# A change to a kernel

A Trainium2 kernel in raw Bass for eight cores. Each change is traced through the code before it is run; then its result is given, and at the end why.

## The inputs

From the reference program:

~~~python
D_MODEL = 2048
BATCH = 2
SEQ = 4096
DEPTH = 1
HEAD_DIM = 128
N_HEADS_DIL = 8
D_DIL = N_HEADS_DIL * HEAD_DIM
DIL_PATTERNS = ((128, 1), (512, 4), (2048, 16))
BLOCK = 128
N_GROUPS_SG = 4
SG_CHUNK = 128
SG_GROUP_DIM = 128
D_SG = N_GROUPS_SG * SG_GROUP_DIM
N_HEADS_MEM = 4
D_MEM_ATTN = N_HEADS_MEM * HEAD_DIM
N_MEM = 256
D_MIX = D_DIL + D_SG + D_MEM_ATTN
D_IN_PROJ = 3 * D_DIL + 2 * D_SG + D_MEM_ATTN
N_BUCKETS = 32
MAX_DISTANCE = 2048
D_FF = -(-(8 * D_MODEL) // (3 * 256)) * 256
DEEPNORM_ALPHA = (2 * DEPTH) ** 0.25
DEEPNORM_BETA = (8 * DEPTH) ** -0.25
LN_EPS = 1e-5
kernel_name = "hybrid_dilated_sgmlp_memxattn_deepnorm_block"
def setup_inputs(seed: int = 0) -> dict:
    key = jax.random.key(seed)
    ks = jax.random.split(key, 20)
    n = jax.random.normal
    f32 = jnp.float32
    return {
        "x": n(ks[0], (BATCH, SEQ, D_MODEL), f32),
        "mem": n(ks[1], (BATCH, N_MEM, D_MODEL), f32),
        "w_in": n(ks[2], (DEPTH, D_MODEL, D_IN_PROJ), f32) * D_MODEL ** -0.5,
        "rel_bias": n(ks[3], (N_BUCKETS, N_HEADS_DIL), f32) * 0.5,
        "sg_ln_g": 1.0 + 0.02 * n(ks[4], (DEPTH, D_SG), f32),
        "sg_ln_b": 0.02 * n(ks[5], (DEPTH, D_SG), f32),
        "w_spatial": n(ks[6], (DEPTH, N_GROUPS_SG, SG_CHUNK, SG_CHUNK), f32) * SG_CHUNK ** -0.5,
        "b_spatial": 1.0 + 0.02 * n(ks[7], (DEPTH, N_GROUPS_SG, SG_CHUNK), f32),
        "w_mem_kv": n(ks[8], (DEPTH, D_MODEL, 2 * D_MEM_ATTN), f32) * D_MODEL ** -0.5,
        "w_out": n(ks[9], (DEPTH, D_MIX, D_MODEL), f32) * (D_MIX ** -0.5 * DEEPNORM_BETA),
        "ln1_g": 1.0 + 0.02 * n(ks[10], (DEPTH, D_MODEL), f32),
        "ln1_b": 0.02 * n(ks[11], (DEPTH, D_MODEL), f32),
        "w_gate": n(ks[12], (DEPTH, D_MODEL, D_FF), f32) * D_MODEL ** -0.5,
        "w_up": n(ks[13], (DEPTH, D_MODEL, D_FF), f32) * D_MODEL ** -0.5,
        "w_down": n(ks[14], (DEPTH, D_FF, D_MODEL), f32) * (D_FF ** -0.5 * DEEPNORM_BETA),
        "ln2_g": 1.0 + 0.02 * n(ks[15], (DEPTH, D_MODEL), f32),
        "ln2_b": 0.02 * n(ks[16], (DEPTH, D_MODEL), f32),
    }
~~~

## The kernel

This version passes the check below. Parts that the changes do not touch are left out, as marked.

~~~python
import contextlib
import math
import numpy as np
import concourse.bass as bass
import concourse.mybir as mybir
from concourse.bass_utils import run_bass_kernel_spmd
F32 = mybir.dt.float32
BF16 = mybir.dt.bfloat16
AF = mybir.ActivationFunctionType
ALU = mybir.AluOpType
K = 1024
NF = 44
ALPHA = float(2.0 ** 0.25)
SCALE = float(128.0 ** -0.5)
LN_EPS = 1e-5
TZROW = 128 * 385 + 128
SBUF_BASE = 16512
GROW = 384
VOWN, VR1H, VR4H, V16A = 0, 1, 2, 3
NVST = 12
KS = [range(0, 1), range(1, 2)] + [range(2 * i, 2 * i + 2) for i in range(1, 8)]
KA = list(range(8, 16)) + list(range(7))
KB = KA + [7]
MEM_OF = {0: [0, 1], 1: [2], 2: [3], 3: [4], 4: [5], 5: [6], 6: [7], 7: []}
GU_ORDER = [(0, 0), (1, 0), (0, 1), (1, 1)] + [(f, tb) for f in range(2, NF) for tb in range(2)]
OWN_T = list(range(16, 24))
HALO_T = list(range(15, -1, -1))
V_ORDER = [(p, t) for p in range(4) for t in OWN_T] + [(p, t) for p in range(4) for t in HALO_T]
V_SEQ = {pt: n for n, pt in enumerate(V_ORDER)}
def head_units(h):
    units = [("r1", i) for i in range(4)] + [("r4", i) for i in range(4)] + [("r16", i) for i in range(4)]
    for j, i in enumerate(MEM_OF[h]):
        units.insert(6 + 4 * j, ("mem", i))
    return units
def feed_plan(sizes, n):
    left, pos, plan = sum(sizes), 0, []
    ends = [sum(sizes[:g + 1]) for g in range(len(sizes))]
    for i in range(n):
        q = -(-left // (2 * (n - i)))
        slots = []
        for _ in range(2):
            m = min(q, left)
            slots.append((m, [g for g, e in enumerate(ends) if pos < e <= pos + m]))
            pos, left = pos + m, left - m
        plan.append(slots)
    return plan
# ... lines 47 to 66 left out
def cols(t, start, step, n):
    return t[:, start:start + step * (n - 1) + 1:step]
def build_program():
    nc = bass.Bass("TRN2", target_bir_lowering=False)
    def din(name, shape):
        return nc.dram_tensor(name, shape, F32, kind="ExternalInput")
# ... lines 73 to 97 left out
    d_out = nc.dram_tensor("out", [1024, 2048], F32, kind="ExternalOutput")
    d_g = nc.dram_tensor("gtab", [1, 24 * GROW], F32)
    d_tz = nc.dram_tensor("tz", [1, 24 * TZROW], F32)
    d_vd = nc.dram_tensor("vd", [4, 3072 * 256], BF16)
    d_x1 = nc.dram_tensor("x1d", [1024, 2048], F32)
    def bcast_rows(handle, n):
        return bass.AP(handle, 0, [[0, 128], [1, n]])
    def piece(handle, i):
        return handle.ap()[i].rearrange("p (k c) -> p k c", c=256)
    def A(name, shape, dt, off):
        return nc.alloc_sbuf_tensor_at(name, shape, dt, offset=SBUF_BASE + int(off))
# ... lines 109 to 113 left out
    def headset(b, off):
        return dict(QT=A(f"QT{b}", [128, 1024], BF16, off), Q16=A(f"QS{b}", [128, 16, 64], BF16, off + 2 * K),
                    KN=A(f"KN{b}", [128, 1536], BF16, off + 4 * K), KH=A(f"KH{b}", [128, 16, 128], BF16, off + 7 * K),
                    KO=A(f"KO{b}", [128, 16, 64], BF16, off + 11 * K))
# ... lines 118 to 153 left out
    woc = [A(f"woc{c}", [128, 16, 512], BF16, 16 * c * K) for c in range(4)]
    x1T = A("x1T", [128, 16, 1024], BF16, 64 * K)
    xc0 = A("xc0", [128, 8, 512], F32, 128 * K)
    xr_off = [160 * K, 166 * K, 172 * K]
    xr = [A(f"xr{i}", [128, 1536], F32, xr_off[i]) for i in range(3)]
    ln1b = A("ln1b", [128, 2048], F32, 144 * K)
    xb = [A("xb0", [128, 2048], BF16, 152 * K), A("xb1", [128, 2048], BF16, 156 * K)]
    stats_c = A("stats_c", [128, 8, 4, 6], F32, 204 * K)
    mv_c = A("mv_c", [128, 8, 4], F32, 204 * K + 768)
    ln1g = A("ln1g", [128, 2048], F32, 196 * K)
    gu = [A("gu0", [128, 16, 256], BF16, 188 * K), A("gu1", [128, 16, 256], BF16, 180 * K),
          A("gu2", [128, 16, 256], BF16, 172 * K)]
    hTa = A("hTa", [128, 32, 1024], BF16, 0)
    hTb = A("hTb", [128, 12, 1024], BF16, 96 * K)
    sgt = [A("sgt0", [128, 512], F32, 196 * K), A("sgt1", [128, 512], F32, 198 * K)]
    wdb = [A("wdA", [128, NF, 256], BF16, 128 * K), A("wdB", [128, NF, 256], BF16, 150 * K)]
    Y0 = A("Y0", [128, 8, 256], F32, 120 * K)
    Y1 = A("Y1", [128, 4, 8, 256], F32, 64 * K)
    Y5 = A("Y5", [128, 3, 8, 256], F32, 172 * K)
    ln2g = A("ln2g", [128, 2048], F32, 128 * K)
    ln2b = A("ln2b", [128, 2048], F32, 136 * K)
    stats_d = A("stats_d", [128, 8, 8, 6], F32, 200 * K)
    mv_d = A("mv_d", [128, 8, 4], F32, 202 * K)
    def hT_ap(f, cs):
        return hTa[:, f, cs] if f < 32 else hTb[:, f - 32, cs]
    def Yt(c):
        return Y0[:, :, :] if c == 0 else Y1[:, c - 1, :, :] if c < 5 else Y5[:, c - 5, :, :]
    def xtile(k, t):
        if t < 16:
            return xTh[:, t // 4, k, (t % 4) * 128:(t % 4 + 1) * 128]
        return xTo[:, k, (t - 16) * 128:(t - 15) * 128]
    st_of, pt_of, st_prev, pt_prev = unit_buffers()
    qk_plan = {h: feed_plan([16] * 8, len(head_units(h))) for h in range(7)}
    wo_plan = feed_plan([15] * 8, 12)
    def qk_names(h):
        own = [("q", h, 0), ("q", h, 1), ("ko", h, 0), ("ko", h, 1)]
        halo = [("kh", h, 3), ("kh", h, 2), ("kh", h, 1), ("kh", h, 0)]
        return halo + own if h == 7 else own + halo
    def by_dve(name):
        if name[0] == "v":
            return V_SEQ[name[1:]] % 2 == 0
        if name[0] == "km":
            return name[1] % 2 == 0
        if name[0] == "vm":
            return name[2] % 2 == 0
        return name[0] in ("ko", "kh") and name[2] in ((0,) if name[0] == "ko" else (3, 1))
    with contextlib.ExitStack() as st:
        psf = [st.enter_context(nc.psum_tensor(f"psf{i}", [128, 512], F32)) for i in range(8)]
        def sem(name):
            return st.enter_context(nc.semaphore(name))
        full = [sem(f"full{b}") for b in range(8)]
        free = [sem(f"free{b}") for b in range(8)]
        p0_in = [sem(f"p0_in{s}") for s in range(9)]
        ring_in = [sem(f"ring_in{i}") for i in range(4)]
        xth_in = [sem(f"xth_in{i}") for i in range(4)]
        c0_in, c1_in, ln1g_in, ln1b_in, ln2_in = sem("c0_in"), sem("c1_in"), sem("ln1g_in"), sem("ln1b_in"), sem("ln2_in")
        mem_in, kvs_in = sem("mem_in"), [sem("kvs_in0"), sem("kvs_in1")]
        g_out, tz_out = sem("g_out"), sem("tz_out")
        vst_out = [sem(f"vst_out{i}") for i in range(NVST)]
        v1_in, v4_in, v16_in = sem("v1_in"), sem("v4_in"), sem("v16_in")
        t1_in, t4_in, t16_in = sem("t1_in"), sem("t4_in"), sem("t16_in")
        wo_in = [sem(f"wo_in{c}") for c in range(4)]
        xc0_in, xr_in = sem("xc0_in"), [sem(f"xr_in{i}") for i in range(3)]
        x1_out = [sem(f"x1_out{t}") for t in range(8)]
        gu_in, wd_in = [sem(f"gu_in{i}") for i in range(3)], [sem("wd_in0"), sem("wd_in1")]
        y_in, out_done = [sem(f"y_in{c}") for c in range(8)], sem("out_done")
        consts = sem("consts")
        sg_var, sg_std, vln_ready, mixed = sem("sg_var"), sem("sg_std"), sem("vln_ready"), sem("mixed")
        t16o_set = sem("t16o_set")
        p_ready = [sem(f"p_ready{i}") for i in range(4)]
        rdm_ready, rden, normed = sem("rdm_ready"), sem("rden"), sem("normed")
        ln1_var, ln1_std, x1_piece, xb_piece = sem("ln1_var"), sem("ln1_std"), sem("x1_piece"), sem("xb_piece")
        ln2_var, ln2_std, y_piece = sem("ln2_var"), sem("ln2_std"), sem("y_piece")
        dve_step, act_step = sem("dve_step"), sem("act_step")
        PS = {}
        def bank(name):
            return psf[PS[name][0]]
        def wait_full(e, name):
            e.wait_ge(full[PS[name][0]], PS[name][1])
        def wait_free(e, name):
            e.wait_ge(free[PS[name][0]], PS[name][1])
        p_nth, p_n = {}, [0] * 4
        for h in range(8):
            for u in head_units(h):
# ... lines 238 to 241 left out
        with nc.Block() as block:
            @block.tensor
            def _(e):
                def begin(name):
                    n = len(PS)
                    PS[name] = (n % 8, n // 8 + 1)
                    if n >= 8:
                        e.wait_ge(free[n % 8], n // 8)
                    return psf[n % 8]
                GT = [(g, tb) for g in range(4) for tb in range(2)]
                for g, tb in GT:
                    begin(("u", g, tb))
                for s in range(9):
# ... lines 255 to 260 left out
                    else:
                        for g, tb in GT:
# ... lines 263 to 265 left out
                            ins.then_inc(full[PS["u", g, tb][0]], 1)
                def group(name, lhs, rhs, width=512, n=16):
                    ps = begin(name)
                    for k in range(n):
                        ins = e.matmul(ps[:, 0:width], lhsT=lhs(k), rhs=rhs(k), start=(k == 0), stop=(k == n - 1))
                    ins.then_inc(full[PS[name][0]], 1)
# ... lines 272 to 281 left out
                def v_group(p, t):
                    group(("v", p, t), lambda k: xtile(k, t), lambda k: ring[p][:, k, :], 256)
                def mix_group(i):
                    g, half = i // 2, i % 2
                    pv = begin(("mix", i))[:, :].rearrange("p (c i) -> p c i", i=128)
                    e.wait_ge(vln_ready, 4 * half + 4)
                    for ch in range(4):
                        ins = e.matmul(pv[:, ch, :], lhsT=vln[:, 4 * half + ch, g * 128:(g + 1) * 128], rhs=wsTm[:, g, :],
                                       start=True, stop=True)
                    ins.then_inc(full[PS["mix", i][0]], 1)
# ... lines 292 to 299 left out
                def halo_values(p):
                    for t in HALO_T:
                        if p == 0 and t % 4 == 3:
                            e.wait_ge(xth_in[t // 4], 32)
                        v_group(p, t)
                def qm_groups(heads, slot, loads):
                    e.wait_ge(ring_in[slot], 16 * loads)
                    for h in heads:
                        for tb in range(2):
                            group(("qm", h, tb), lambda k: ring[slot][:, k, (h % 2) * 128:(h % 2 + 1) * 128],
                                  lambda k: xTo[:, k, tb * 512:(tb + 1) * 512])
# ... lines 311 to 325 left out
                def qk_feed(h):
                    e.wait_ge(ring_in[h % 2], 16 * (h // 2 + (2 if h % 2 == 0 else 3)))
                    sl = ring[h % 2]
                    for name in qk_names(h):
                        c0 = 0 if name[0] == "q" else 128
                        ps = begin(name)
                        for k in range(16):
                            rhs = xTh[:, name[2], k, :] if name[0] == "kh" else xTo[:, k, name[2] * 512:(name[2] + 1) * 512]
                            ins = e.matmul(ps[:, :], lhsT=sl[:, k, c0:c0 + 128], rhs=rhs, start=(k == 0), stop=(k == 15))
                            if k == 15:
                                ins.then_inc(full[PS[name][0]], 1)
                            yield
# ... lines 338 to 351 left out
                def scores(h, kind, i):
                    H = hs[h % 2]
# ... lines 354 to 463 left out
                def wo_mm(c, t, ps, j):
                    k = KB[j]
                    ins = e.matmul(ps[:, :], lhsT=ocatT[:, k, t * 128:(t + 1) * 128], rhs=woc[c][:, k, :],
                                   start=(j == 0), stop=(j == 15))
                    if j == 15:
                        ins.then_inc(full[PS["wo", t, c][0]], 1)
                def transposes(t):
                    e.wait_ge(xb_piece, 3 * t + 3)
                    for half in range(2):
                        pb = begin(("tr", t, half))[:, :].bitcast(BF16)
                        for kk in range(8):
                            k = half * 8 + kk
                            ins = e.transpose(out=pb[:, kk * 128:(kk + 1) * 128], in_=xb[t % 2][:, k * 128:(k + 1) * 128],
                                              identity=identb[:, :])
                        ins.then_inc(full[PS["tr", t, half][0]], 1)
                def wo_c0(t):
                    ps = begin(("wo0b", t))
                    e.matmul(ps[:, :], lhsT=ocatT[:, 7, t * 128:(t + 1) * 128], rhs=woc[0][:, 7, :],
                             start=True, stop=True).then_inc(full[PS["wo0b", t][0]], 1)
# ... lines 483 to 501 left out
                        if t == 0:
                            wo_mm(c, 0, held[c], 15)
                        else:
                            ps = begin(("wo", t, c))
                            for j in range(16):
                                wo_mm(c, t, ps, j)
                transposes(6)
                for n, (f, tb) in enumerate(GU_ORDER):
                    if tb == 0:
                        e.wait_ge(gu_in[f % 3], 16 * (f // 3 + 1))
                    if f == 0:
                        for t in range(4 * tb, 4 * tb + 4):
                            wait_free(e, ("tr", t, 1))
                    w = gu[f % 3]
                    group(("gate", f, tb), lambda k: w[:, k, 0:128], lambda k: x1T[:, k, tb * 512:(tb + 1) * 512])
                    if n == 1:
                        transposes(7)
                    group(("up", f, tb), lambda k: w[:, k, 128:256], lambda k: x1T[:, k, tb * 512:(tb + 1) * 512])
                for c in range(8):
                    e.wait_ge(wd_in[c % 2], 64 * (c // 2 + 1))
                    for t in range(8):
                        if c == 0 and t % 4 == 0:
                            wait_free(e, ("up", NF - 1, t // 4))
                        group(("dn", c, t), lambda k: hT_ap(k, slice(t * 128, (t + 1) * 128)), lambda k: wdb[c % 2][:, k, :], 256, NF)
            @block.scalar
            def _(e):
                steps = 0
                for g in range(4):
                    for tb in range(2):
                        name = ("u", g, tb)
                        wait_full(e, name)
                        e.activation(out=uT[:, g, tb * 512:(tb + 1) * 512], in_=bank(name)[:, :],
                                     func=AF.Gelu_apprx_tanh).then_inc(free[PS[name][0]], 1)
                for pi in range(2):
                    for t in range(8):
                        name = ("vg", pi, t)
                        wait_full(e, name)
                        e.activation(out=vg[:, t, pi * 256:(pi + 1) * 256], in_=bank(name)[:, 0:256],
                                     func=AF.Gelu_apprx_tanh).then_inc(free[PS[name][0]], 1)
                def v_evac(p, t):
                    n = V_SEQ[p, t]
                    if n % 2 == 0:
                        return
                    name = ("v", p, t)
                    wait_full(e, name)
                    if n >= NVST:
                        e.wait_ge(vst_out[n % NVST], 16 * (n // NVST))
                    e.copy(out=vst[n % NVST][:, :], in_=bank(name)[:, 0:256]).then_inc(free[PS[name][0]], 1)
                for p in range(4):
                    for j, t in enumerate(OWN_T):
                        v_evac(p, t)
                        if p < 2 and j % 2 == 1:
                            c = 4 * p + j // 2
                            e.wait_ge(sg_var, c + 1)
                            e.sqrt(out=mv_b[:, c, 2:3], in_=mv_b[:, c, 2:3]).then_inc(sg_std, 1)
                def qm_evacs(heads):
                    for h in heads:
                        for tb in range(2):
                            name = ("qm", h, tb)
                            wait_full(e, name)
                            e.mul(out=ocatT[:, 12 + h, tb * 512:(tb + 1) * 512], in_=bank(name)[:, :],
                                  mul=SCALE).then_inc(free[PS[name][0]], 1)
                for t in HALO_T:
                    v_evac(0, t)
                for h in (1, 3):
                    name = ("km", h)
                    wait_full(e, name)
                    e.copy(out=KmT[:, h, :], in_=bank(name)[:, 0:256]).then_inc(free[PS[name][0]], 1)
                for t in HALO_T:
                    v_evac(1, t)
# ... lines 572 to 574 left out
                for pi in range(2):
                    name = ("vm", pi, 1)
                    wait_full(e, name)
                    e.copy(out=Vm[:, 1, pi * 256:(pi + 1) * 256], in_=bank(name)[:, 0:256]).then_inc(free[PS[name][0]], 1)
                for t in HALO_T:
                    v_evac(2, t)
# ... lines 581 to 584 left out
                def qk_evac(name):
# ... lines 586 to 588 left out
                    H = hs[h % 2]
# ... lines 590 to 598 left out
                    else:
                        ins = e.copy(out=H["KH"][:, :, 32 * tb:32 * tb + 32], in_=by_16)
                    ins.then_inc(free[PS[name][0]], 1)
                def free_probabilities(key):
                    for was in pt_prev[key]:
                        if was is not None:
                            wait_full(e, ("mn", was[2]) if was[1] == "mem" else ("pv",) + was)
                def exps(h, kind, i):
                    key = (h, kind, i)
                    free_probabilities(key)
                    if kind == "mem":
                        for m in range(2):
                            name = ("ms", i, m)
                            wait_full(e, name)
                            e.activation(out=pTt[pt_of[key][m]][:, :], in_=bank(name)[:, :],
                                         func=AF.Exp).then_inc(free[PS[name][0]], 1)
                        return
                    s = pt_of[key][0]
# ... lines 617 to 621 left out
                def weighted_evac(h, kind, i):
                    if kind == "mem":
                        wait_full(e, ("md", i))
                        if i >= 1:
                            wait_free(e, ("mn", i - 1))
                        e.activation(out=rdm[:, :], in_=bank(("md", i))[:, :], func=AF.Ln).then_inc(free[PS["md", i][0]], 1)
                        wait_free(e, ("md", i))
                        e.activation(out=rdm[:, :], in_=rdm[:, :], func=AF.Exp, scale=-1.0).then_inc(rdm_ready, 1)
                    elif kind == "r1" and i % 2 == 1:
# ... lines 631 to 634 left out
                        e.copy(out=acc[:, :, 256 * i:256 * i + 256],
                               in_=bank(name)[:, :].rearrange("p (a q) -> p a q", a=2)).then_inc(free[PS[name][0]], 1)
                for name in qk_names(0):
                    qk_evac(name)
# ... lines 639 to 656 left out
                def ln1_copies(t):
                    if t >= 2:
                        wait_full(e, ("tr", t - 2, 1))
                    for i, (cs, src) in enumerate(((slice(0, 512), xc0[:, t, :]), (slice(512, 1280), xr[t % 3][:, 0:768]),
                                                   (slice(1280, 2048), xr[t % 3][:, 768:1536]))):
                        e.wait_ge(x1_piece, 3 * t + i + 1)
                        e.copy(out=xb[t % 2][:, cs], in_=src).then_inc(xb_piece, 1)
                def transposed(t):
                    for half in range(2):
                        name = ("tr", t, half)
                        wait_full(e, name)
                        e.copy(out=x1T[:, half * 8:half * 8 + 8, t * 128:(t + 1) * 128],
                               in_=bank(name)[:, :].bitcast(BF16).rearrange("p (k d) -> p k d", d=128)).then_inc(free[PS[name][0]], 1)
                for t in range(8):
                    if t >= 2:
# ... lines 672 to 679 left out
                for n, (f, tb) in enumerate(GU_ORDER):
                    name = ("gate", f, tb)
                    wait_full(e, name)
                    if f >= 1:
                        wait_free(e, ("up", f - 1, tb))
                    e.activation(out=sgt[tb][:, :], in_=bank(name)[:, :], func=AF.Silu).then_inc(free[PS[name][0]], 1)
                    if n == 1:
                        transposed(7)
                for t in range(8):
                    e.wait_ge(ln2_var, t + 1)
                    e.sqrt(out=mv_d[:, t, 2:3], in_=mv_d[:, t, 2:3]).then_inc(ln2_std, 1)
            @block.vector
            def _(e):
                steps = 0
                e.memset(relx[32:33, :], -30000.0).then_inc(dve_step, 1)
                steps += 1
                e.wait_ge(c0_in, 64)
                e.tensor_copy(out=identb[:, :], in_=identf[:, :]).then_inc(consts, 1)
                e.tensor_copy(out=vones[:, :, :], in_=validf[:, :].unsqueeze(2).broadcast_to([128, 4, 128])).then_inc(consts, 1)
                e.wait_ge(dve_step, steps)
                e.tensor_copy(out=relrep[:, :, :], in_=relx[:, :].unsqueeze(1).broadcast_to([33, 16, 8])).then_inc(consts, 1)
                e.wait_ge(c1_in, 80)
                e.tensor_tensor(out=wsTm[:, :, :], in0=wsTf[:, :, :], in1=trilf[:, :].unsqueeze(1).broadcast_to([128, 4, 128]),
                                op=ALU.mult).then_inc(consts, 1)
                for r in range(3):
                    name = ("rel", r)
                    wait_full(e, name)
                    e.tensor_copy(out=gsb[:, r, :], in_=bank(name)[:, 0:384]).then_inc(free[PS[name][0]], 1)
                def v_evac(p, t):
                    n = V_SEQ[p, t]
                    if n % 2 == 1:
                        return
                    name = ("v", p, t)
                    wait_full(e, name)
                    if n >= NVST:
                        e.wait_ge(vst_out[n % NVST], 16 * (n // NVST))
                    e.tensor_copy(out=vst[n % NVST][:, :], in_=bank(name)[:, 0:256]).then_inc(free[PS[name][0]], 1)
                for p in range(4):
                    for j, t in enumerate(OWN_T):
                        v_evac(p, t)
                        if p < 2 and j % 2 == 1:
# ... lines 721 to 723 left out
                            wait_free(e, ("vg", 1, c))
                            e.bn_stats(out=stats_b[:, c, :], in_=vg[:, c, :]).then_inc(dve_step, 1)
                            steps += 1
                            e.wait_ge(dve_step, steps)
                            e.bn_aggr(out=mv[:, 0:2], in_=stats_b[:, c, :]).then_inc(dve_step, 1)
                            steps += 1
                            e.wait_ge(dve_step, steps)
                            e.tensor_scalar_add(out=mv[:, 2:3], in0=mv[:, 1:2], scalar1=LN_EPS).then_inc(sg_var, 1)
                            e.wait_ge(sg_std, c + 1)
                            e.reciprocal(out=mv[:, 2:3], in_=mv[:, 2:3]).then_inc(dve_step, 1)
                            steps += 1
                            e.wait_ge(dve_step, steps)
                            e.scalar_tensor_tensor(out=vg[:, c, :], in0=vg[:, c, :], scalar=mv[:, 0:1], in1=sgg[:, :],
                                                   op0=ALU.subtract, op1=ALU.mult).then_inc(dve_step, 1)
                            steps += 1
                            e.wait_ge(dve_step, steps)
                            e.scalar_tensor_tensor(out=vln[:, c, :], in0=vg[:, c, :], scalar=mv[:, 2:3], in1=sgb[:, :],
                                                   op0=ALU.mult, op1=ALU.add).then_inc(vln_ready, 1)
                        if p >= 2 and j % 2 == 1:
                            i = 2 * (j // 2) + (p - 2)
# ... lines 744 to 749 left out
                            e.tensor_tensor(out=tmpA[:, :, :], in0=bank(name)[:, :].rearrange("p (c i) -> p c i", i=128),
                                            in1=bsbc[:, g, :].unsqueeze(1).broadcast_to([128, 4, 128]),
                                            op=ALU.add).then_inc(free[PS[name][0]], 1)
                            wait_free(e, name)
                            wait_free(e, ("u", g, half))
                            e.tensor_tensor(out=ocatT[:, 8 + g, half * 512:(half + 1) * 512],
                                            in0=tmpA[:, :, :].rearrange("p c i -> p (c i)"),
                                            in1=uT[:, g, half * 512:(half + 1) * 512], op=ALU.mult).then_inc(mixed, 1)
                for t in HALO_T:
                    v_evac(0, t)
                for h in (0, 2):
                    name = ("km", h)
                    wait_full(e, name)
                    e.tensor_copy(out=KmT[:, h, :], in_=bank(name)[:, 0:256]).then_inc(free[PS[name][0]], 1)
                for t in HALO_T:
                    v_evac(1, t)
                for pi in range(2):
                    name = ("vm", pi, 0)
                    wait_full(e, name)
                    e.tensor_copy(out=Vm[:, 0, pi * 256:(pi + 1) * 256], in_=bank(name)[:, 0:256]).then_inc(free[PS[name][0]], 1)
                for p in (2, 3):
                    for t in HALO_T:
# ... lines 772 to 774 left out
                def qk_evac(name):
# ... lines 776 to 778 left out
                    H = hs[h % 2]
# ... lines 780 to 785 left out
                    else:
                        if tb == 3:
                            e.tensor_copy(out=H["KN"][:, 0:512], in_=ps[:, :])
                        ins = e.tensor_copy(out=H["KH"][:, :, 32 * tb:32 * tb + 32], in_=by_16)
                    ins.then_inc(free[PS[name][0]], 1)
                def add_bias(h, kind, i):
                    if kind == "mem":
# ... lines 793 to 817 left out
                    else:
                        T = T1 if kind == "r1" else T4
                        ins = e.tensor_tensor(out=s[:, :].rearrange("p (b j) -> p b j", b=2),
                                              in0=ps[:, :].rearrange("p (b j) -> p b j", b=2),
                                              in1=T[:, :].unsqueeze(1).broadcast_to([128, 2, 256]), op=ALU.add)
                    ins.then_inc(free[PS[name][0]], 1)
                def weighted_evac(h, kind, i):
                    if kind == "mem":
# ... lines 826 to 829 left out
                        e.tensor_tensor(out=ocatT[:, 12 + hm, tb * 512:(tb + 1) * 512], in0=bank(name)[:, :], in1=rdm[:, :],
                                        op=ALU.mult).then_inc(free[PS[name][0]], 1)
                        return
                    name = ("pv", h, kind, i)
# ... lines 834 to 849 left out
                    else:
# ... lines 851 to 854 left out
                        ins = e.tensor_tensor(out=to, in0=ps[:, :].rearrange("p (a c i) -> p a c i", a=2, i=64), in1=to, op=ALU.add)
                    ins.then_inc(free[PS[name][0]], 1)
                def head_norm(h):
                    e.wait_ge(rden, h + 1)
                    e.tensor_tensor(out=ocatT[:, h, :], in0=acc[:, 0, :], in1=acc[:, 1, :], op=ALU.mult).then_inc(normed, 1)
                def wo0_evac(t):
                    name = ("wo0", t)
                    wait_full(e, name)
                    if t == 0:
                        e.wait_ge(xc0_in, 16)
                    e.scalar_tensor_tensor(out=xc0[:, t, :], in0=xc0[:, t, :], scalar=ALPHA, in1=bank(name)[:, :],
                                           op0=ALU.mult, op1=ALU.add).then_inc(free[PS[name][0]], 1)
                for name in qk_names(0):
                    qk_evac(name)
# ... lines 869 to 888 left out
                def wo0b_evac(t):
                    name = ("wo0b", t)
                    wait_full(e, name)
                    wait_free(e, ("wo0", t))
                    e.tensor_tensor(out=xc0[:, t, :], in0=bank(name)[:, :], in1=xc0[:, t, :],
                                    op=ALU.add).then_inc(free[PS[name][0]], 1)
                    wait_free(e, name)
                    e.bn_stats(out=stats_c[:, t, 0, :], in_=xc0[:, t, :])
                def wo_evac(t, c):
                    name = ("wo", t, c)
                    wait_full(e, name)
                    if c == 1:
                        e.wait_ge(xr_in[t % 3], 16 * (t // 3 + 1))
                    ap = xr[t % 3][:, (c - 1) * 512:c * 512]
                    e.scalar_tensor_tensor(out=ap, in0=ap, scalar=ALPHA, in1=bank(name)[:, :], op0=ALU.mult,
                                           op1=ALU.add).then_inc(free[PS[name][0]], 1)
                    wait_free(e, name)
                    return e.bn_stats(out=stats_c[:, t, c, :], in_=ap)
                def ln1_norm(t, steps):
                    mv = mv_c[:, t, :]
                    e.wait_ge(ln1_std, t + 1)
                    e.reciprocal(out=mv[:, 2:3], in_=mv[:, 2:3]).then_inc(dve_step, 1)
                    steps += 1
                    e.wait_ge(dve_step, steps)
                    if t == 0:
                        e.wait_ge(ln1g_in, 16)
                        e.wait_ge(ln1b_in, 16)
                    for ap, cs in ((xc0[:, t, :], slice(0, 512)), (xr[t % 3][:, 0:768], slice(512, 1280)),
                                   (xr[t % 3][:, 768:1536], slice(1280, 2048))):
                        e.scalar_tensor_tensor(out=ap, in0=ap, scalar=mv[:, 0:1], in1=ln1g[:, cs], op0=ALU.subtract,
                                               op1=ALU.mult).then_inc(dve_step, 1)
                        steps += 1
                        e.wait_ge(dve_step, steps)
                        e.scalar_tensor_tensor(out=ap, in0=ap, scalar=mv[:, 2:3], in1=ln1b[:, cs], op0=ALU.mult,
                                               op1=ALU.add).then_inc(x1_piece, 1)
                    return steps
                for t in range(8):
# ... lines 926 to 929 left out
                    wo_evac(t, 2)
                    wo_evac(t, 3).then_inc(dve_step, 1)
                    steps += 1
                    e.wait_ge(dve_step, steps)
                    e.bn_aggr(out=mv_c[:, t, 0:2], in_=stats_c[:, t, :, :].rearrange("p c s -> p (c s)")).then_inc(dve_step, 1)
                    steps += 1
                    e.wait_ge(dve_step, steps)
                    e.tensor_scalar_add(out=mv_c[:, t, 2:3], in0=mv_c[:, t, 1:2], scalar1=LN_EPS).then_inc(ln1_var, 1)
                steps = ln1_norm(7, steps)
                for f, tb in GU_ORDER:
                    name = ("up", f, tb)
                    wait_full(e, name)
                    wait_free(e, ("gate", f, tb))
                    e.tensor_tensor(out=hT_ap(f, slice(tb * 512, (tb + 1) * 512)), in0=bank(name)[:, :], in1=sgt[tb][:, :],
                                    op=ALU.mult).then_inc(free[PS[name][0]], 1)
                def ln2_norm(t, steps):
                    mv = mv_d[:, t, :]
                    e.wait_ge(ln2_std, t + 1)
                    e.reciprocal(out=mv[:, 2:3], in_=mv[:, 2:3]).then_inc(dve_step, 1)
                    steps += 1
                    e.wait_ge(dve_step, steps)
                    if t == 0:
                        e.wait_ge(ln2_in, 32)
                    for ap, lo, n in ((Y1[:, :, t, :], 0 + 256, 4), (Y5[:, :, t, :], 1280, 3), (Y0[:, t:t + 1, :], 0, 1)):
                        g_ap = ln2g[:, lo:lo + 256 * n].rearrange("p (c d) -> p c d", d=256)
                        b_ap = ln2b[:, lo:lo + 256 * n].rearrange("p (c d) -> p c d", d=256)
                        e.scalar_tensor_tensor(out=ap, in0=ap, scalar=mv[:, 0:1], in1=g_ap, op0=ALU.subtract,
                                               op1=ALU.mult).then_inc(dve_step, 1)
                        steps += 1
                        e.wait_ge(dve_step, steps)
                        e.scalar_tensor_tensor(out=ap, in0=ap, scalar=mv[:, 2:3], in1=b_ap, op0=ALU.mult,
                                               op1=ALU.add).then_inc(y_piece, 1)
                    return steps
                for c in range(8):
                    e.wait_ge(y_in[c], 16)
                    for t in range(8):
                        name = ("dn", c, t)
                        ap = Yt(c)[:, t, :]
                        wait_full(e, name)
                        e.scalar_tensor_tensor(out=ap, in0=ap, scalar=ALPHA, in1=bank(name)[:, 0:256], op0=ALU.mult,
                                               op1=ALU.add).then_inc(free[PS[name][0]], 1)
                        wait_free(e, name)
                        ins = e.bn_stats(out=stats_d[:, t, c, :], in_=ap)
                        if c == 7:
                            ins.then_inc(dve_step, 1)
                            steps += 1
                            e.wait_ge(dve_step, steps)
                            e.bn_aggr(out=mv_d[:, t, 0:2], in_=stats_d[:, t, :, :].rearrange("p c s -> p (c s)")).then_inc(dve_step, 1)
                            steps += 1
                            e.wait_ge(dve_step, steps)
                            e.tensor_scalar_add(out=mv_d[:, t, 2:3], in0=mv_d[:, t, 1:2], scalar1=LN_EPS).then_inc(ln2_var, 1)
                            if t >= 1:
                                steps = ln2_norm(t - 1, steps)
                steps = ln2_norm(7, steps)
            @block.gpsimd
            def _(e):
                def cast(out, in_):
                    return e.dma_start(out=out, in_=in_, max_dma_last_dim=4096)
                xTo_v = d_xTo.ap().rearrange("p (k t) -> p k t", t=1024)
                winu_v = d_winu.ap().rearrange("p (k c) -> p k c", c=512)
                for s in range(9):
                    ks = slice(KS[s][0], KS[s][-1] + 1)
                    cast(uw[:, ks, :], winu_v[:, ks, :]).then_inc(p0_in[s], 16)
                    cast(xTo[:, ks, :], xTo_v[:, ks, :]).then_inc(p0_in[s], 16)
                cast(ring[2][:, :, :], piece(d_winsg, 0)).then_inc(ring_in[2], 16)
                cast(ring[3][:, :, :], piece(d_winsg, 1)).then_inc(ring_in[3], 16)
                wait_full(e, ("u", 3, 1))
                cast(ring[0][:, :, :], piece(d_winv, 0)).then_inc(ring_in[0], 16)
                cast(ring[1][:, :, :], piece(d_winv, 1)).then_inc(ring_in[1], 16)
                def load_xTh(tb):
                    v = d_xTh.ap()[tb].rearrange("p (k t) -> p k t", t=512)
                    for i in range(2):
                        cast(xTh[:, tb, 8 * i:8 * i + 8, :], v[:, 8 * i:8 * i + 8, :]).then_inc(xth_in[tb], 16)
# ... lines 1003 to 1031 left out
                def load_wo(c):
                    v = d_wout.ap()[c].rearrange("p (k c) -> p k c", c=512)
                    for i in range(2):
                        cast(woc[c][:, 8 * i:8 * i + 8, :], v[:, 8 * i:8 * i + 8, :]).then_inc(wo_in[c], 16)
# ... lines 1036 to 1041 left out
                def load_gu(f):
                    cast(gu[f % 3][:, :, :], piece(d_wgu, f)).then_inc(gu_in[f % 3], 16)
# ... lines 1044 to 1049 left out
                def load_wd(c):
                    v = d_wd.ap()[c].rearrange("p (k c) -> p k c", c=256)
                    for i in range(4):
                        cast(wdb[c % 2][:, 11 * i:11 * i + 11, :], v[:, 11 * i:11 * i + 11, :]).then_inc(wd_in[c % 2], 16)
                for f in range(NF - 3):
                    wait_full(e, ("up", f, 1))
                    load_gu(f + 3)
                    if f in (8, 16):
# ... lines 1058 to 1062 left out
                for c in range(2, 8):
                    wait_full(e, ("dn", c - 2, 7))
                    load_wd(c)
            @block.sync
            def _(e):
# ... lines 1068 to 1083 left out
                def vsrc(h, tok, dims):
                    return bass.AP(d_vd, ((h // 2) * 3072 + tok) * 256 + (h % 2) * 128, dims)
                def load_V1(h):
                    e.dma_start(out=Vt[:, 0:9, :], in_=vsrc(h, 1920, [[256, 128], [128 * 256, 9], [1, 128]])).then_inc(v1_in, 16)
                    e.dma_start(out=T1[:, :], in_=bass.AP(d_tz, (3 * h) * TZROW + 127, [[384, 128], [1, 256]])).then_inc(t1_in, 16)
                def load_V4(h):
                    for m in range(3):
                        e.dma_start(out=Vt[:, 9 + 4 * m:13 + 4 * m, :],
                                    in_=vsrc(h, 1536 + 512 * m, [[4 * 256, 128], [256, 4], [1, 128]])).then_inc(v4_in, 16)
                    e.dma_start(out=T4[:, :], in_=bass.AP(d_tz, (3 * h + 1) * TZROW + 127, [[384, 128], [1, 256]])).then_inc(t4_in, 16)
                def load_V16(h):
                    e.dma_start(out=Vt[:, 21:37, :], in_=vsrc(h, 0, [[16 * 256, 128], [256, 16], [1, 128]])).then_inc(v16_in, 16)
                    for ci in range(2):
                        e.dma_start(out=Vt[64 * ci:64 * ci + 64, 37:45, :],
                                    in_=vsrc(h, 2048 + ci, [[16 * 256, 64], [2 * 256, 8], [1, 128]])).then_inc(v16_in, 16)
                    off = (3 * h + 2) * TZROW + 127
                    e.dma_start(out=T16h[:, :], in_=bass.AP(d_tz, off + 128, [[384, 128], [1, 64]])).then_inc(t16_in, 16)
                    e.dma_start(out=T16o[0:64, 0:64], in_=bass.AP(d_tz, off, [[384, 64], [1, 64]])).then_inc(t16_in, 16)
                    e.dma_start(out=T16o[64:128, 64:128], in_=bass.AP(d_tz, off, [[384, 64], [1, 64]])).then_inc(t16_in, 16)
# ... lines 1103 to 1120 left out
                def load_xr(t):
                    e.dma_start(out=xr[t % 3][:, :], in_=d_xo.ap()[t * 128:(t + 1) * 128, 512:2048]).then_inc(xr_in[t % 3], 16)
# ... lines 1123 to 1125 left out
                e.wait_ge(normed, 8)
                e.dma_start(out=ln1g[:, :], in_=bcast_rows(d_ln1g, 2048)).then_inc(ln1g_in, 16)
                e.dma_start(out=ln1b[:, :], in_=bcast_rows(d_ln1b, 2048)).then_inc(ln1b_in, 16)
                load_xr(2)
                for t in range(8):
                    e.wait_ge(x1_piece, 3 * t + 3)
                    e.dma_start(out=d_x1.ap()[t * 128:(t + 1) * 128, 0:512], in_=xc0[:, t, :]).then_inc(x1_out[t], 16)
                    e.dma_start(out=d_x1.ap()[t * 128:(t + 1) * 128, 512:2048], in_=xr[t % 3][:, :]).then_inc(x1_out[t], 16)
                    if t + 3 < 8:
                        e.wait_ge(xb_piece, 3 * t + 3)
                        e.wait_ge(x1_out[t], 32)
                        load_xr(t + 3)
                x1_v = d_x1.ap().rearrange("(t p) c -> p t c", p=128)
                for t in range(8):
                    e.wait_ge(x1_out[t], 32)
                wait_full(e, ("wo", 7, 3))
                e.dma_start(out=Y0[:, :, :], in_=x1_v[:, :, 0:256]).then_inc(y_in[0], 16)
                wait_full(e, ("up", NF - 1, 1))
                for c in range(1, 8):
                    e.dma_start(out=Yt(c), in_=x1_v[:, :, c * 256:(c + 1) * 256]).then_inc(y_in[c], 16)
                wait_full(e, ("dn", 6, 7))
                e.dma_start(out=ln2g[:, :], in_=bcast_rows(d_ln2g, 2048)).then_inc(ln2_in, 16)
                e.dma_start(out=ln2b[:, :], in_=bcast_rows(d_ln2b, 2048)).then_inc(ln2_in, 16)
                n = 0
                for t in range(8):
                    rows = slice(t * 128, (t + 1) * 128)
                    for ap, lo, w in ((Y1[:, :, t, :], 256, 4), (Y5[:, :, t, :], 1280, 3), (Y0[:, t:t + 1, :], 0, 1)):
                        n += 1
                        e.wait_ge(y_piece, n)
                        e.dma_start(out=d_out.ap()[rows, lo:lo + 256 * w].rearrange("p (c d) -> p c d", d=256),
                                    in_=ap).then_inc(out_done, 16)
                e.wait_ge(out_done, 16 * n)
    return nc
def _tile_k(w):
    kd, c = w.shape
    return np.ascontiguousarray(w.reshape(kd // 128, 128, c).transpose(1, 0, 2)).reshape(128, (kd // 128) * c)
def _t5_bucket(dist):
    d = np.maximum(dist, 1).astype(np.float32)
    large = 16 + (np.log(d / np.float32(16)) / np.float32(math.log(2048 / 16)) * np.float32(16)).astype(np.int32)
    large = np.minimum(large, 31)
    return np.where(dist < 16, dist, large)
_NC_CACHE = {}
def kernel(x, mem, w_in, rel_bias, sg_ln_g, sg_ln_b, w_spatial, b_spatial, w_mem_kv, w_out,
           ln1_g, ln1_b, w_gate, w_up, w_down, ln2_g, ln2_b):
    f32 = np.float32
    x = np.asarray(x, f32)
    mem = np.asarray(mem, f32)
    w_in0 = np.asarray(w_in, f32)[0]
    wkv0 = np.asarray(w_mem_kv, f32)[0]
    wout0 = np.asarray(w_out, f32)[0]
# ... lines 1176 to 1211 left out
        lo = 1024 * q - 2048
# ... lines 1213 to 1237 left out
~~~

## The check

Each version is built for the chip and then run in the instruction-level simulator with its race detector on. The run must end, and the outputs must be finite and agree with the reference within bounds. A version can fail by a data race, a semaphore race, a deadlock, NaN or inf, wrong values, a read of memory that it has not written, or a refusal by the build. The simulator fills memory that was never written with NaN and refuses most reads of bytes that still belong to an earlier tile.

## Change 1, to the kernel above

~~~diff
--- before.py
+++ after.py
@@ -23,6 +23,8 @@
 KB = KA + [7]
 MEM_OF = {0: [0, 1], 1: [2], 2: [3], 3: [4], 4: [5], 5: [6], 6: [7], 7: []}
 GU_ORDER = [(0, 0), (1, 0), (0, 1), (1, 1)] + [(f, tb) for f in range(2, NF) for tb in range(2)]
+DN_ORDER = ([(c, t) for c in range(6) for t in range(8)] + [(6, t) for t in range(4)] + [(7, t) for t in range(4)]
+            + [(c, t) for t in range(4, 8) for c in (6, 7)])
 OWN_T = list(range(16, 24))
 HALO_T = list(range(15, -1, -1))
 V_ORDER = [(p, t) for p in range(4) for t in OWN_T] + [(p, t) for p in range(4) for t in HALO_T]
@@ -169,15 +171,18 @@
     wdb = [A("wdA", [128, NF, 256], BF16, 128 * K), A("wdB", [128, NF, 256], BF16, 150 * K)]
     Y0 = A("Y0", [128, 8, 256], F32, 120 * K)
     Y1 = A("Y1", [128, 4, 8, 256], F32, 64 * K)
-    Y5 = A("Y5", [128, 3, 8, 256], F32, 172 * K)
-    ln2g = A("ln2g", [128, 2048], F32, 128 * K)
-    ln2b = A("ln2b", [128, 2048], F32, 136 * K)
-    stats_d = A("stats_d", [128, 8, 8, 6], F32, 200 * K)
-    mv_d = A("mv_d", [128, 8, 4], F32, 202 * K)
+    Y5 = A("Y5", [128, 8, 256], F32, 172 * K)
+    Yr = [A(f"Yr{i}", [128, 512], F32, (180 + 2 * i if i < 3 else 204) * K) for i in range(4)]
+    ln2g = A("ln2g", [128, 2048], F32, 186 * K)
+    ln2b = A("ln2b", [128, 2048], F32, 194 * K)
+    stats_d = A("stats_d", [128, 8, 8, 6], F32, 202 * K)
+    mv_d = A("mv_d", [128, 8, 4], F32, 203 * K + 512)
     def hT_ap(f, cs):
         return hTa[:, f, cs] if f < 32 else hTb[:, f - 32, cs]
-    def Yt(c):
-        return Y0[:, :, :] if c == 0 else Y1[:, c - 1, :, :] if c < 5 else Y5[:, c - 5, :, :]
+    def Yc(c):
+        return Y0[:, :, :] if c == 0 else Y1[:, c - 1, :, :] if c < 5 else Y5[:, :, :]
+    def Yt(c, t):
+        return Yc(c)[:, t, :] if c < 6 else Yr[t % 4][:, (c - 6) * 256:(c - 5) * 256]
     def xtile(k, t):
         if t < 16:
             return xTh[:, t // 4, k, (t % 4) * 128:(t % 4 + 1) * 128]
@@ -216,7 +221,8 @@
         xc0_in, xr_in = sem("xc0_in"), [sem(f"xr_in{i}") for i in range(3)]
         x1_out = [sem(f"x1_out{t}") for t in range(8)]
         gu_in, wd_in = [sem(f"gu_in{i}") for i in range(3)], [sem("wd_in0"), sem("wd_in1")]
-        y_in, out_done = [sem(f"y_in{c}") for c in range(8)], sem("out_done")
+        y_in, out_done = [sem(f"y_in{c}") for c in range(6)], sem("out_done")
+        yr_in, yr_out = [sem(f"yr_in{i}") for i in range(4)], [sem(f"yr_out{i}") for i in range(4)]
         consts = sem("consts")
         sg_var, sg_std, vln_ready, mixed = sem("sg_var"), sem("sg_std"), sem("vln_ready"), sem("mixed")
         t16o_set = sem("t16o_set")
@@ -517,12 +523,12 @@
                     if n == 1:
                         transposes(7)
                     group(("up", f, tb), lambda k: w[:, k, 128:256], lambda k: x1T[:, k, tb * 512:(tb + 1) * 512])
-                for c in range(8):
-                    e.wait_ge(wd_in[c % 2], 64 * (c // 2 + 1))
-                    for t in range(8):
-                        if c == 0 and t % 4 == 0:
-                            wait_free(e, ("up", NF - 1, t // 4))
-                        group(("dn", c, t), lambda k: hT_ap(k, slice(t * 128, (t + 1) * 128)), lambda k: wdb[c % 2][:, k, :], 256, NF)
+                for c, t in DN_ORDER:
+                    if t == 0:
+                        e.wait_ge(wd_in[c % 2], 64 * (c // 2 + 1))
+                    if c == 0 and t % 4 == 0:
+                        wait_free(e, ("up", NF - 1, t // 4))
+                    group(("dn", c, t), lambda k: hT_ap(k, slice(t * 128, (t + 1) * 128)), lambda k: wdb[c % 2][:, k, :], 256, NF)
             @block.scalar
             def _(e):
                 steps = 0
@@ -950,7 +956,8 @@
                     e.wait_ge(dve_step, steps)
                     if t == 0:
                         e.wait_ge(ln2_in, 32)
-                    for ap, lo, n in ((Y1[:, :, t, :], 0 + 256, 4), (Y5[:, :, t, :], 1280, 3), (Y0[:, t:t + 1, :], 0, 1)):
+                    for ap, lo, n in ((Y1[:, :, t, :], 256, 4), (Y5[:, t:t + 1, :], 1280, 1), (Y0[:, t:t + 1, :], 0, 1),
+                                      (Yr[t % 4][:, :].rearrange("p (c d) -> p c d", d=256), 1536, 2)):
                         g_ap = ln2g[:, lo:lo + 256 * n].rearrange("p (c d) -> p c d", d=256)
                         b_ap = ln2b[:, lo:lo + 256 * n].rearrange("p (c d) -> p c d", d=256)
                         e.scalar_tensor_tensor(out=ap, in0=ap, scalar=mv[:, 0:1], in1=g_ap, op0=ALU.subtract,
@@ -960,26 +967,29 @@
                         e.scalar_tensor_tensor(out=ap, in0=ap, scalar=mv[:, 2:3], in1=b_ap, op0=ALU.mult,
                                                op1=ALU.add).then_inc(y_piece, 1)
                     return steps
-                for c in range(8):
-                    e.wait_ge(y_in[c], 16)
-                    for t in range(8):
-                        name = ("dn", c, t)
-                        ap = Yt(c)[:, t, :]
-                        wait_full(e, name)
-                        e.scalar_tensor_tensor(out=ap, in0=ap, scalar=ALPHA, in1=bank(name)[:, 0:256], op0=ALU.mult,
-                                               op1=ALU.add).then_inc(free[PS[name][0]], 1)
-                        wait_free(e, name)
-                        ins = e.bn_stats(out=stats_d[:, t, c, :], in_=ap)
-                        if c == 7:
-                            ins.then_inc(dve_step, 1)
-                            steps += 1
-                            e.wait_ge(dve_step, steps)
-                            e.bn_aggr(out=mv_d[:, t, 0:2], in_=stats_d[:, t, :, :].rearrange("p c s -> p (c s)")).then_inc(dve_step, 1)
-                            steps += 1
-                            e.wait_ge(dve_step, steps)
-                            e.tensor_scalar_add(out=mv_d[:, t, 2:3], in0=mv_d[:, t, 1:2], scalar1=LN_EPS).then_inc(ln2_var, 1)
-                            if t >= 1:
-                                steps = ln2_norm(t - 1, steps)
+                for c, t in DN_ORDER:
+                    name = ("dn", c, t)
+                    ap = Yt(c, t)
+                    if c < 6:
+                        if t == 0:
+                            e.wait_ge(y_in[c], 16)
+                    else:
+                        e.wait_ge(yr_in[t % 4], 16 * (t // 4 + 1))
+                    wait_full(e, name)
+                    e.scalar_tensor_tensor(out=ap, in0=ap, scalar=ALPHA, in1=bank(name)[:, 0:256], op0=ALU.mult,
+                                           op1=ALU.add).then_inc(free[PS[name][0]], 1)
+                    wait_free(e, name)
+                    ins = e.bn_stats(out=stats_d[:, t, c, :], in_=ap)
+                    if c == 7:
+                        ins.then_inc(dve_step, 1)
+                        steps += 1
+                        e.wait_ge(dve_step, steps)
+                        e.bn_aggr(out=mv_d[:, t, 0:2], in_=stats_d[:, t, :, :].rearrange("p c s -> p (c s)")).then_inc(dve_step, 1)
+                        steps += 1
+                        e.wait_ge(dve_step, steps)
+                        e.tensor_scalar_add(out=mv_d[:, t, 2:3], in0=mv_d[:, t, 1:2], scalar1=LN_EPS).then_inc(ln2_var, 1)
+                        if t >= 1:
+                            steps = ln2_norm(t - 1, steps)
                 steps = ln2_norm(7, steps)
             @block.gpsimd
             def _(e):
@@ -1141,20 +1151,29 @@
                 wait_full(e, ("wo", 7, 3))
                 e.dma_start(out=Y0[:, :, :], in_=x1_v[:, :, 0:256]).then_inc(y_in[0], 16)
                 wait_full(e, ("up", NF - 1, 1))
-                for c in range(1, 8):
-                    e.dma_start(out=Yt(c), in_=x1_v[:, :, c * 256:(c + 1) * 256]).then_inc(y_in[c], 16)
-                wait_full(e, ("dn", 6, 7))
+                for c in range(1, 6):
+                    e.dma_start(out=Yc(c), in_=x1_v[:, :, c * 256:(c + 1) * 256]).then_inc(y_in[c], 16)
+                wait_free(e, ("up", NF - 1, 1))
+                def load_Yr(t):
+                    e.dma_start(out=Yr[t % 4][:, :], in_=d_x1.ap()[t * 128:(t + 1) * 128, 1536:2048]).then_inc(yr_in[t % 4], 16)
+                for t in range(4):
+                    load_Yr(t)
                 e.dma_start(out=ln2g[:, :], in_=bcast_rows(d_ln2g, 2048)).then_inc(ln2_in, 16)
                 e.dma_start(out=ln2b[:, :], in_=bcast_rows(d_ln2b, 2048)).then_inc(ln2_in, 16)
-                n = 0
                 for t in range(8):
                     rows = slice(t * 128, (t + 1) * 128)
-                    for ap, lo, w in ((Y1[:, :, t, :], 256, 4), (Y5[:, :, t, :], 1280, 3), (Y0[:, t:t + 1, :], 0, 1)):
-                        n += 1
-                        e.wait_ge(y_piece, n)
+                    for i, (ap, lo, w) in enumerate(((Y1[:, :, t, :], 256, 4), (Y5[:, t:t + 1, :], 1280, 1), (Y0[:, t:t + 1, :], 0, 1))):
+                        e.wait_ge(y_piece, 4 * t + i + 1)
                         e.dma_start(out=d_out.ap()[rows, lo:lo + 256 * w].rearrange("p (c d) -> p c d", d=256),
                                     in_=ap).then_inc(out_done, 16)
-                e.wait_ge(out_done, 16 * n)
+                    e.wait_ge(y_piece, 4 * t + 4)
+                    e.dma_start(out=d_out.ap()[rows, 1536:2048], in_=Yr[t % 4][:, :]).then_inc(yr_out[t % 4], 16)
+                    if t + 4 < 8:
+                        e.wait_ge(yr_out[t % 4], 16 * (t // 4 + 1))
+                        load_Yr(t + 4)
+                e.wait_ge(out_done, 16 * 24)
+                for i in range(4):
+                    e.wait_ge(yr_out[i], 32)
     return nc
 def _tile_k(w):
     kd, c = w.shape
~~~

### Trace

1. The hunks, in order.
 - `DN_ORDER` is a new list of (c, t) pairs.
 - `Y5` shrinks to [128, 8, 256]. Four `Yr` buffers [128, 512] appear, and `ln2g`, `ln2b`, `stats_d`, `mv_d` move. `Yc(c)` and `Yt(c, t)` replace `Yt(c)`.
 - `y_in` drops to 6 semaphores; `yr_in` and `yr_out`, four each, are added.
 - The tensor engine's `dn` loop runs over `DN_ORDER`.
 - `ln2_norm` makes four pieces per tile instead of three.
 - The vector loop runs over `DN_ORDER` and waits `yr_in` for c of 6 and 7.
 - Sync loads c 1 to 5 whole, adds a `wait_free`, loads `Yr` by tile, loads ln2 earlier, and stores four pieces per tile, recycling `Yr`.

2. Is the order complete and equal on both engines? There are 48 pairs for c 0–5, then (6,0..3), (7,0..3), then (6,4),(7,4) through (6,7),(7,7): 48 + 8 + 8 = 64. The tensor and vector engines iterate the same list. PSUM banks therefore rotate and are evacuated in one order, and `begin` still waits on `free` for the previous use.

3. Weights. `if t == 0` waits `wd_in[c % 2]` for `64 * (c // 2 + 1)`. (6,0) waits 256 on `wd_in[0]`, and (7,0) waits 256 on `wd_in[1]`. GpSimd reloads c=6 after `("dn", 4, 7)` and c=7 after `("dn", 5, 7)`. Both precede the first use in program order on the tensor engine. From (6,0) on, wdA and wdB are read alternately; does anything overwrite them? The last loads are c=6 and 7, and ln2 has left 128K. Nothing does.

4. The address map in this phase, in K past `SBUF_BASE`:
 - hTa 0–64, Y1 64–96, hTb 96–120, Y0 120–128, wdA 128–150, wdB 150–172.
 - Y5 172–180, Yr0–2 180–186, ln2g 186–194, ln2b 194–202.
 - stats_d 202–203.5 (8·8·6·4 = 1536 B), mv_d 128 B from 203.5, Yr3 204–206.
 
 These are disjoint. The top is 16512 + 206·1024 = 227456 bytes, under the 224 KiB (229376) that the Trainium skill gives for an active partition.

5. Who held those bytes before? gu2 is 172–180, gu1 180–188, gu0 188–196, sgt0 and sgt1 196–200, ln1g 196–204, and stats_c and mv_c start at 204. `wait_full(e, ("up", NF - 1, 1))` follows the last matmul that reads any gu buffer or x1T; the Trainium skill states that matmuls complete in program order. Y1 and Y5 are therefore safe at that point.

6. Does ln2b at 194–202 overrun live sgt data? The last sgt[1] read is the vector multiply for up (43,1), and `wait_full` alone does not cover it. The new `wait_free(e, ("up", NF - 1, 1))` stands before both ln2 loads, and that multiply increments the semaphore. sgt[0] for (43,0) was read earlier on the same in-order engine. The scalar engine's writes precede through `wait_free(e, ("gate", f, tb))`. The question closes.

7. stats_d and mv_d lie in old ln1g. Its last reader is `ln1_norm(7)`, earlier on the vector engine and followed by 88 `up` evacuations with waits. Yr3 overlies stats_c and mv_c: their vector users are before the gate phase, and the scalar sqrt was awaited through `ln1_std`. The load sits behind the same `wait_free`. Older tenants of 204–206K may be in left-out lines, and no verdict is drawn from them.

8. Sources. `load_Yr(t)` reads d_x1 rows of t, columns 1536–2048. Sync has already waited `x1_out[t]` to 32 for all eight tiles. Tile width 512 equals c 6 and 7. `Yt(6, t)` takes columns 0–256 of `Yr` and `Yt(7, t)` takes 256–512, which agrees.

9. Recycling, first trip. Yr0 for t=0 is updated at (6,0) and (7,0), each after `yr_in[0]` ≥ 16. `ln2_norm(0)` runs at (7,1) and raises `y_piece` to 4. Sync waits 1, 2, 3 for Y1, Y5, Y0, then 4 for Yr0. It stores that, waits `yr_out[0]` ≥ 16 and issues `load_Yr(4)`. The store has then finished reading, and `bn_stats` reads lie earlier on the vector queue than the normalisation that signalled. The overwrite is ordered.

10. Can the ring deadlock?
 - (6,4) waits `yr_in[0]` ≥ 32 and needs norm(0), done at (7,1).
 - (6,5) needs norm(1), done at (7,2).
 - (6,6) needs norm(2), done at (7,3).
 - (6,7) needs norm(3), which runs at (7,4), before (6,5) is reached.
 
 Sync takes tiles in the same order, and its store of tile 3 needs only norm(3). Norm(0) waits `ln2_in` ≥ 32, issued before the sync loop and without waiting for `dn`. No cycle exists. Had all of (6,4..7) preceded (7,4), (6,7) would have blocked; the interleaving avoids that.

11. Semaphores. Each `yr_in[i]` gets a second 16 only after the vector engine passed its first waits, and each `yr_out[i]` likewise after sync's own wait. The ends are 32 each. `y_piece` reaches 8·4 = 32, and sync's last wait is 4·7 + 4 = 32. `out_done` carries 3·8 = 24 stores, waited in full as 16·24. `ln2_in` is waited at its total. Printed semaphores go from 113 to 119, against the 256 on the core, of which some are reserved.

12. Vector hazards. Every update waits its own `free` increment before `bn_stats`. At c=7, `bn_stats` increments `dve_step` and is waited before `bn_aggr`. Are all eight statistics of tile t written by then? For t=5, (6,5) immediately precedes (7,5), and c 0–5 came long before, so yes. `ln2_var` rises for t = 0..7 in order, which is how the scalar loop consumes it. `mv_d[:, t, 2:3]` is then awaited through `ln2_std`.

13. Shapes. The pieces are [128,4,256], [128,1,256], [128,1,256] and [128,2,256], with lo 256, 1280, 0, 1536. Gamma, beta and `d_out` slices match these and cover 0–2048 once. Only one operand of each `dn` update is in PSUM, and outputs are fp32 in SBUF, which is legal for the vector engine.

14. Weighing. No printed line gives a fault. The riskiest new accesses are the early `ln2b` load over sgt, closed by `wait_free(e, ("up", NF - 1, 1))`, and the `Yr` refill, closed by `e.wait_ge(yr_out[t % 4], 16 * (t // 4 + 1))`. Arithmetic is unchanged. A pass is the forecast, with small doubt left for the hidden lines.

Verdict before the run: it passes the check (chance of passing: 93 in 100).

### Result

The version passed the check. It also gave the right result on a Trainium2 chip.

## Why change 1 passed

A near version deadlocked:

~~~text
DeadlockException: Deadlock detected!
simulate(): machine quiescent with 5 timeline(s) still parked — deadlock:
  Core 0: DVE waits for SP, SP waits for DVE.
  Core 0: DVE is stuck at I-15029 (EventSemaphore, just before kernel.py:979): yr_in0 (Sem189) is 16 and must be >= 32. SP I-15878 (DMACopy, kernel.py:1158) would add 16, but comes 9 instructions after I-15869, where SP is stuck; 1 more instruction would add to it.
  Core 0: SP is stuck at I-15869 (EventSemaphore, just before kernel.py:1167): y_piece (Sem214) is 0 and must be >= 1. DVE I-15058 (TensorScalarPtr, kernel.py:967) would add 1, but comes 29 instructions after I-15029, where DVE is stuck; 31 more instructions would add to it.
[cut]
~~~

From that version to this one (the hunks that bear on the fault; 3 others are left out):

~~~diff
--- before.py
+++ after.py
@@ -173,5 +173,5 @@
     Y1 = A("Y1", [128, 4, 8, 256], F32, 64 * K)
     Y5 = A("Y5", [128, 8, 256], F32, 172 * K)
-    Yr = [A(f"Yr{i}", [128, 512], F32, (180 + 2 * i) * K) for i in range(3)]
+    Yr = [A(f"Yr{i}", [128, 512], F32, (180 + 2 * i if i < 3 else 204) * K) for i in range(4)]
     ln2g = A("ln2g", [128, 2048], F32, 186 * K)
     ln2b = A("ln2b", [128, 2048], F32, 194 * K)
@@ -975,5 +975,5 @@
                             e.wait_ge(y_in[c], 16)
                     else:
-                        e.wait_ge(yr_in[t % 3], 16 * (t // 3 + 1))
+                        e.wait_ge(yr_in[t % 4], 16 * (t // 4 + 1))
                     wait_full(e, name)
                     e.scalar_tensor_tensor(out=ap, in0=ap, scalar=ALPHA, in1=bank(name)[:, 0:256], op0=ALU.mult,
@@ -1156,6 +1156,6 @@
                 wait_free(e, ("up", NF - 1, 1))
                 def load_Yr(t):
-                    e.dma_start(out=Yr[t % 3][:, :], in_=d_x1.ap()[t * 128:(t + 1) * 128, 1536:2048]).then_inc(yr_in[t % 3], 16)
-                for t in range(3):
+                    e.dma_start(out=Yr[t % 4][:, :], in_=d_x1.ap()[t * 128:(t + 1) * 128, 1536:2048]).then_inc(yr_in[t % 4], 16)
+                for t in range(4):
                     load_Yr(t)
                 e.dma_start(out=ln2g[:, :], in_=bcast_rows(d_ln2g, 2048)).then_inc(ln2_in, 16)
@@ -1168,11 +1168,11 @@
                                     in_=ap).then_inc(out_done, 16)
                     e.wait_ge(y_piece, 4 * t + 4)
-                    e.dma_start(out=d_out.ap()[rows, 1536:2048], in_=Yr[t % 3][:, :]).then_inc(yr_out[t % 3], 16)
-                    if t + 3 < 8:
-                        e.wait_ge(yr_out[t % 3], 16 * (t // 3 + 1))
-                        load_Yr(t + 3)
+                    e.dma_start(out=d_out.ap()[rows, 1536:2048], in_=Yr[t % 4][:, :]).then_inc(yr_out[t % 4], 16)
+                    if t + 4 < 8:
+                        e.wait_ge(yr_out[t % 4], 16 * (t // 4 + 1))
+                        load_Yr(t + 4)
                 e.wait_ge(out_done, 16 * 24)
-                for i in range(3):
-                    e.wait_ge(yr_out[i], 16 * (3 if i < 2 else 2))
+                for i in range(4):
+                    e.wait_ge(yr_out[i], 32)
     return nc
 def _tile_k(w):
~~~

The place most open to breaking is the refill of `Yr` against `DN_ORDER`. Tile 0's slot can be reloaded only after `ln2_norm(0)`, which the vector engine runs at (7,1), behind (6,0) to (6,3) in its own queue. So four tiles must be resident before the first refill, and `for t in range(4): load_Yr(t)` supplies them. The first second-generation wait is then at (6,4), where `16 * (t // 4 + 1)` is 32, after norms 0 to 2. (6,7) needs norm 3, done at (7,4). Sync's loop stores and refills in the same tile order.

The near version had three slots under the same order. At (6,3), `16 * (t // 3 + 1)` is 32 on slot 0, while only tile 0's load had landed. The message shows exactly that: `yr_in0` is 16 and must be 32; SP I-15878, the refill, comes behind I-15869, which waits for `y_piece` to reach 1; DVE I-15058 would add it, 29 instructions after the parked I-15029. The deciding rule comes from the code: a ring must hold every tile that one queue touches before the instruction that releases the oldest.

The trace in hindsight. The forecast was right. Step 10 decided it: it matched each second wait on `yr_in` to the norm that releases its slot, and saw that order against ring depth is what matters. It tested a different counterexample order, not a shallower ring, but by the same rule. Step 3 is false in "From (6,0) on, wdA and wdB are read alternately": (6,0) to (6,3) all read wdA, (7,0) to (7,3) all read wdB, and alternation begins at (6,4); its conclusion is unaffected. Recounts agree: 64 groups, 227456 bytes, semaphores 113 to 119, 32 `y_piece` counts, 24 `out_done` stores. Step 7's doubt about left-out tenants of 204–206K produced no reported race and no wrong chip result.

To carry over. When whole-resident tiles are replaced by a ring refilled from another queue, walk the consumer's order and count the tiles it touches before the instruction that releases the oldest one; the ring needs at least that many slots.
